# A change to a kernel

A Trainium2 kernel in Tile for eight cores. Each change is traced through the code before it is run; then its result is given, and at the end why.

## The inputs

From the reference program:

~~~python
D_MODEL = 1024
BATCH = 1
SEQ = 256
DEPTH = 1
CHUNK = 64
EPS = 1e-6
GLA_HEADS = 4
GLA_DK = 64
GLA_DV = 128
GLA_GATE_RANK = 16
GLA_GATE_TAU = 16.0
GLA_GATE_BIAS_INIT = 2.0
ATT_HEADS = 8
ATT_DH = 64
N_BACK_CHUNKS = 8
BAND_CHUNKS = N_BACK_CHUNKS + 1
REL_CLIP = 256
MASK_VALUE = -1e30
N_EXPERTS = 32
TOP_K = 4
D_FF = D_MODEL
SWIGLU_ALPHA = 1.702
SWIGLU_LIMIT = 7.0
MOE_BLOCK = 256
GLA_QK_W = GLA_HEADS * GLA_DK
GLA_V_W = GLA_HEADS * GLA_DV
ATT_W = ATT_HEADS * ATT_DH
MIX_W = GLA_V_W + ATT_W
IN_SIZES = (GLA_QK_W, GLA_QK_W, GLA_V_W, GLA_GATE_RANK, GLA_V_W, ATT_W, ATT_W, ATT_W)
IN_W = sum(IN_SIZES)
IN_SPLITS = [int(s) for s in np.cumsum(IN_SIZES)[:-1]]
kernel_name = "hybrid_gla_bandattn_moe_block"
_drawn_inputs = setup_float32
def setup_float32(seed: int = 0) -> dict:
    key = jax.random.key(0)
    ks = jax.random.split(key, 17)
    f32 = jnp.float32
    L, D = DEPTH, D_MODEL
    nrm = lambda k, shape, s: jax.random.normal(k, shape, f32) * s
    return {
        "x": nrm(ks[0], (BATCH, SEQ, D), 1.0),
        "norm1_g": 1.0 + nrm(ks[1], (L, D), 0.02),
        "w_in": nrm(ks[2], (L, D, IN_W), D ** -0.5),
        "gla_gate_up": nrm(ks[3], (L, GLA_GATE_RANK, GLA_QK_W), GLA_GATE_RANK ** -0.5),
        "gla_gate_bias": GLA_GATE_BIAS_INIT + nrm(ks[4], (L, GLA_QK_W), 0.1),
        "gla_norm_g": 1.0 + nrm(ks[5], (L, GLA_DV), 0.02),
        "q_norm_g": 1.0 + nrm(ks[6], (L, ATT_DH), 0.02),
        "k_norm_g": 1.0 + nrm(ks[7], (L, ATT_DH), 0.02),
        "rel_bias": nrm(ks[8], (L, ATT_HEADS, 2 * REL_CLIP + 1), 0.3),
        "w_out": nrm(ks[9], (L, MIX_W, D), MIX_W ** -0.5),
        "norm2_g": 1.0 + nrm(ks[10], (L, D), 0.02),
        "router_w": nrm(ks[11], (L, D, N_EXPERTS), D ** -0.5),
        "router_b": nrm(ks[12], (L, N_EXPERTS), 0.01),
        "moe_w_in": nrm(ks[13], (L, N_EXPERTS, D, 2 * D_FF), D ** -0.5),
        "moe_b_in": nrm(ks[14], (L, N_EXPERTS, 2 * D_FF), 0.01),
        "moe_w_out": nrm(ks[15], (L, N_EXPERTS, D_FF, D), D_FF ** -0.5),
        "moe_b_out": nrm(ks[16], (L, N_EXPERTS, D), 0.01),
    }
def setup_float32(seed=0):
    import zlib
    import numpy as np
    out = dict(_drawn_inputs(seed))
    spreads = {}
    factors = {'q_norm_g': 3.012,
     'k_norm_g': 8.0,
     'moe_b_in': 8.0,
     'moe_b_out': 8.0,
     'gla_norm_g': 2.912,
     'router_b': 2.815}
    for name, (base, spread) in spreads.items():
        noise = np.random.default_rng([zlib.crc32(name.encode()), seed]).standard_normal(out[name].shape)
        drawn = base * np.exp(spread * noise) if base else spread * noise
        out[name] = __import__('jax').numpy.asarray(drawn.astype(out[name].dtype))
    for name, factor in factors.items():
        out[name] = (out[name] * factor).astype(out[name].dtype)
    return out
def setup_inputs():
    return {k: jnp.asarray(v).astype(jnp.bfloat16) for k, v in setup_float32(0).items()}
~~~

## The kernel

This version passes the check below.

~~~python
import contextlib
from concourse import mybir
import concourse.bass as bass
CORES = ("core_a", "core_b", "hbm")
BF = mybir.dt.bfloat16
FP = mybir.dt.float16
F32 = mybir.dt.float32
ACT = mybir.ActivationFunctionType
ALU = mybir.AluOpType
AX = mybir.AxisListType
GROUPS = [list(range(8))]
EPS = 1e-6
NE = 4
CAP = 64
RING = 15
WARM = 12
AHEAD = 3
def input_shard_spec():
    return {
        "rel_bias": (None, CORES, None),
        "moe_w_in": (None, CORES, None, None),
        "moe_w_out": (None, CORES, None, None),
        "moe_b_in": (None, CORES, None),
        "moe_b_out": (None, CORES, None),
    }
def kernel(tc, ins, outs):
    nc = tc.nc
    V, S, G, T = nc.vector, nc.scalar, nc.gpsimd, nc.tensor
    out = outs[0]
    x = ins["x"][0]
    w_in = ins["w_in"][0]
    w_out = ins["w_out"][0]
    with contextlib.ExitStack() as es, tc.sbuf_pool(name="sb", bufs=1) as sb, tc.sbuf_pool(name="wr", bufs=RING) as wr, \
            tc.psum_pool(name="pp", bufs=8) as pp:
        def st(shape, dt, name, tag=None):
            return sb.tile(shape, dt, name=name, tag=tag or name)
        def ps(shape=(128, 512), dt=F32, name="ps"):
            return pp.tile(list(shape), dt, name=name, tag="ps")
        MA = st([128, 8, 256], FP, "MA")
        XA = st([128, 8, 256], FP, "XA")
        rf = st([128, 8, 256], FP, "rf")
        OA = st([128, 8, 256], FP, "OA")
        PIECES = [(0, 256), (512, 128), (768, 128)]
        Yp = [st([128, 8, n], FP, f"Y{col}") for col, n in PIECES]
        bufs = [MA, XA, rf, OA] + Yp
        cc = es.enter_context(tc.collective(replica_groups=GROUPS, shared_outs=[b[:] for b in bufs], sems=len(bufs)))
        recv = {id(b): s for b, s in zip(bufs, cc.sems)}
        def exchange(dst, src, **pattern):
            sem = recv[id(dst)]
            inc = cc.remote_dma_broadcast_einops(dst[:], src, remote_sem=sem, **pattern)
            cc.wait_inc(sem, inc, acquire=[dst[:]])
        def allgather(dst, src):
            exchange(dst, src, repeat="R p f -> S p R f")
        gr = st([16, 128], BF, "gr")
        S.dma_start(out=gr[0:8, :], in_=ins["norm1_g"][0].rearrange("(k p) -> k p", p=128))
        S.dma_start(out=gr[8:16, :], in_=ins["norm2_g"][0].rearrange("(k p) -> k p", p=128))
        xn = st([128, 2, 1024], BF, "xn", "A")
        for t in range(2):
            S.dma_start(out=xn[:, t, :], in_=x[128 * t:128 * t + 128, :])
        pid = nc.sync.partition_id()
        pidg = nc.gpsimd.partition_id()
        half = pid // 2
        par = pid % 2
        W = st([128, 8, 528], BF, "W", "W")
        wv = w_in.rearrange("(k p) n -> p k n", p=128)
        LR, QK, CC, OGQ = 0, 16, 144, 400
        cols = [(0, 1024 + 0 * pid, 16),
                (16, pid * 64 + 1552, 64),
                (80, pid * 64 + 2064, 64),
                (144, half * 64 + 256, 64),
                (208, pid * 64 + 512, 64),
                (272, pid * 64 + 576 - par * 128, 64),
                (336, pid * 64 + 2576, 64),
                (400, pid * 64 + 1040, 64),
                (464, half * 64, 64)]
        for d, off, n in cols:
            nc.sync.dma_start(out=W[:, :, d:d + n], in_=wv[:, :, bass.ds(off, n)])
        wo = st([128, 8, 128], BF, "wo")
        wov = w_out.rearrange("(h r p) n -> h p r n", h=2, p=64)
        for h in range(2):
            nc.sync.dma_start(out=wo[64 * h:64 * h + 64, :, :], in_=wov[h][:, :, bass.ds(pid * 128, 128)])
        xsl = st([128, 2, 128], BF, "xsl")
        pv = nc.vector.partition_id()
        V.tensor_copy(xsl[:], xn[:, :, bass.ds(pv * 128, 128)])
        ht = st([128, 2, 128], BF, "ht")
        gqk = st([128, 1], BF, "gqk")
        gn = st([64, 1], BF, "gn")
        up = st([32, 64], BF, "up")
        rw = st([128, 8, 32], BF, "rw")
        rbb = st([128, 32], BF, "rbb")
        bi = st([128, 128], BF, "bi")
        bo = st([128, 256], BF, "bo")
        rel = ins["rel_bias"][0, 0]
        halfg = pidg // 2
        wi_d = ins["moe_w_in"][0].rearrange("e (k p) n -> e p k n", p=128)
        wo_d = ins["moe_w_out"][0].rearrange("e (k p) n -> e p k n", p=128)
        chunks = {}
        last = []
        def pace(inst):
            if len(last) >= AHEAD:
                tc.add_manual_dep(inst.ins, last[-AHEAD].ins.name,
                                  mybir.DependencyInfo(mybir.DependencyClass.Sync, mybir.DependencyReason.DATA),
                                  reason="bounded weight prefetch")
            last.append(inst)
        def load_in(e, c):
            w = wr.tile([128, 8, 512], BF, name="w", tag="w")
            for h in range(2):
                pace(nc.sync.dma_start(out=w[:, :, 256 * h:256 * h + 256],
                                       in_=wi_d[e][:, :, 1024 * h + 256 * c:1024 * h + 256 * c + 256]))
            chunks[("i", e, c)] = w
        def load_out(e, h):
            w = wr.tile([128, 8, 512], BF, name="w", tag="w")
            if (e, h) == (NE - 1, 1):
                for q in range(2):
                    for kh in range(q + 1):
                        ks = slice(4 * kh, 4 * kh + 4 if q else 8)
                        pace(nc.sync.dma_start(out=w[:, ks, 256 * q:256 * q + 256],
                                               in_=wo_d[e][:, ks, 512 + 256 * q:768 + 256 * q]))
            else:
                for q in range(2):
                    pace(nc.sync.dma_start(out=w[:, 4 * q:4 * q + 4, :], in_=wo_d[e][:, 4 * q:4 * q + 4, 512 * h:512 * h + 512]))
            chunks[("o", e, h)] = w
        order = []
        for e in range(NE):
            order += [(load_in, e, c) for c in range(4)] + [(load_out, e, h) for h in range(2)]
        for f, e, c in order[:RING]:
            f(e, c)
        def sel(dst, src, pattern, base, cm, op, fill):
            G.affine_select(out=dst, in_=src, compare_op=op, fill=fill, base=base, pattern=pattern, channel_multiplier=cm)
        nc.scalar.preload_act_table_set("natural_log_exp_and_others")
        idf = st([128, 128], F32, "idf")
        G.memset(idf[:], 0.0)
        sel(idf[:], idf[:], [[-1, 128]], 0, 1, ALU.not_equal, 1.0)
        idb = st([128, 128], BF, "idb")
        V.tensor_copy(idb[:], idf[:])
        idh = st([128, 128], FP, "idh")
        V.tensor_copy(idh[:], idf[:])
        jx = st([128, 128], BF, "jx")
        G.memset(jx[:], 0.0)
        sel(jx[:], jx[:], [[1, 128]], -127, 1, ALU.not_equal, 1.0)
        um = st([128, 128], F32, "um")
        G.memset(um[:], 1.0)
        sel(um[:], um[:], [[-1, 128]], 0, 1, ALU.is_gt, 0.0)
        V.memset(um[64:128, 0:64], 0.0)
        ind = st([128, 2], F32, "ind")
        V.memset(ind[:], 0.0)
        V.memset(ind[0:64, 0:1], 1.0)
        V.memset(ind[64:128, 1:2], 1.0)
        bd = st([128, 128], BF, "bd")
        V.memset(bd[:], 0.0)
        V.memset(bd[0:64, 0:64], 1.0 / 64)
        V.memset(bd[64:128, 64:128], 1.0 / 64)
        m128 = st([128, 64], BF, "m128")
        V.memset(m128[:], 1.0 / 128)
        mcol = st([128, 1], BF, "mcol")
        V.memset(mcol[:], 1.0 / 1024)
        tri = st([128, 128], BF, "tri")
        G.memset(tri[:], 1.0)
        sel(tri[:], tri[:], [[1, 128]], 0, -1, ALU.is_gt, 0.0)
        ones = st([128, 128], BF, "ones")
        V.memset(ones[:], 1.0)
        mrow = st([128, 128], BF, "mrow")
        V.memset(mrow[:], 0.0)
        V.memset(mrow[0:1, 0:64], 1.0)
        mneg = st([128, 64], BF, "mneg")
        V.memset(mneg[:], -1e30)
        io = st([128, CAP], F32, "io")
        G.iota(io[:], pattern=[[1, CAP]], base=0, channel_multiplier=0, allow_small_or_imprecise_dtypes=True)
        with nc.allow_non_contiguous_dma(reason="small per-partition parameters"):
            G.dma_start(out=up[0:16, :], in_=ins["gla_gate_up"][0][:, bass.ds(halfg * 64, 64)])
            G.dma_start(out=up[16:17, :], in_=ins["gla_gate_bias"][0][bass.ds(halfg * 64, 64)].rearrange("(o f) -> o f", o=1))
            G.dma_start(out=gqk[0:64, :], in_=ins["q_norm_g"][0].rearrange("(p o) -> p o", o=1))
            G.dma_start(out=gqk[64:128, :], in_=ins["k_norm_g"][0].rearrange("(p o) -> p o", o=1))
            G.dma_start(out=gn[:], in_=ins["gla_norm_g"][0][bass.ds((pidg % 2) * 64, 64)].rearrange("(p o) -> p o", o=1))
            src = rel[129:129 + 128]
            G.dma_start(out=ht[:].rearrange("p a b -> p (a b)"), in_=bass.AP(tensor=src.tensor, offset=src.offset, ap=[[1, 128], [1, 256]]))
            G.dma_start(out=rw[:], in_=ins["router_w"][0].rearrange("(k p) e -> p k e", p=128))
            rsrc = ins["router_b"][0]
            G.dma_start(out=rbb[:], in_=bass.AP(tensor=rsrc.tensor, offset=rsrc.offset, ap=[[0, 128], [1, 32]]))
        G.memset(bi[:], 0.0)
        G.memset(bo[:], 0.0)
        G.dma_start(out=bi[0:16 * NE, :], in_=ins["moe_b_in"][0].rearrange("e (m f) -> (e m) f", f=128))
        G.dma_start(out=bo[0:4 * NE, :], in_=ins["moe_b_out"][0].rearrange("e (b f) -> (e b) f", f=256))
        eps = st([128, 1], F32, "eps")
        V.memset(eps[:], EPS)
        def rsqrt(dst, src, scale=1.0):
            S.activation(dst, src, ACT.Ln, bias=eps[0:dst.shape[0], :], scale=scale)
            S.activation(dst, dst, ACT.Exp, scale=-0.5)
        p = ps((128, 16), BF)
        T.transpose(p[:], gr[:], idb[0:16, 0:16])
        g12 = st([128, 16], F32, "g12")
        V.tensor_copy(g12[:], p[:])
        g1, g2f = g12[:, 0:8], g12[:, 8:16]
        junk = st([128, 1024], BF, "junk", "E")
        ss = st([128, 2], F32, "ss")
        rr = st([128, 2], F32, "rr")
        xs = st([128, 2, 1024], FP, "xs", "B")
        xT = st([128, 8, 256], FP, "xT", "C")
        for t in range(2):
            S.activation(junk[:], xn[:, t, :], ACT.Square, accum_out=ss[:, t:t + 1])
            rsqrt(rr[:, t:t + 1], ss[:, t:t + 1], 1.0 / 1024)
            V.tensor_scalar(out=xs[:, t, :], in0=xn[:, t, :], scalar1=rr[:, t:t + 1], scalar2=None, op0=ALU.mult)
            for hk in range(2):
                p = ps((128, 4, 128), FP)
                for k in range(4):
                    T.transpose(p[:, k, :], xs[:, t, (4 * hk + k) * 128:(4 * hk + k + 1) * 128], idh[:])
                V.tensor_tensor(out=xT[:, 4 * hk:4 * hk + 4, 128 * t:128 * t + 128], in0=p[:],
                                in1=g1[:, 4 * hk:4 * hk + 4].unsqueeze(2).to_broadcast([128, 4, 128]), op=ALU.mult)
        pw = ps()
        for i in range(WARM):
            T.matmul(pw[:], idh[:], xs[:, 0, 0:512], start=True, stop=True)
        def projT(c0, m):
            p = ps((m, 256))
            for k in range(8):
                T.matmul(p[:], W[:, k, c0:c0 + m], xT[:, k, :], start=(k == 0), stop=(k == 7))
            return p
        lrT = st([32, 256], FP, "lrT")
        V.memset(lrT[:], 1.0)
        p = projT(LR, 16)
        V.tensor_copy(lrT[0:16, :], p[:])
        pqk = projT(QK, 128)
        pz = ps((128, 2, 64))
        for t in range(2):
            T.matmul(pz[:, t, :], lrT[0:17, 128 * t:128 * t + 128], up[0:17, :], start=True, stop=True)
        z = st([128, 2, 64], F32, "z")
        na = st([128, 2, 64], F32, "na")
        V.tensor_copy(z[:], pz[:])
        V.scalar_tensor_tensor(out=na[:], in0=z[:], scalar=-1.0, in1=z[:], op0=ALU.mult, op1=ALU.min)
        S.activation(na[:], na[:], ACT.Exp)
        S.activation(na[:], na[:], ACT.Ln, bias=1.0)
        V.scalar_tensor_tensor(out=z[:], in0=z[:], scalar=0.0, in1=na[:], op0=ALU.min, op1=ALU.subtract)
        gqf = st([128, 1], F32, "gqf")
        V.tensor_scalar(out=gqf[0:64, :], in0=gqk[0:64, :], scalar1=0.125, scalar2=None, op0=ALU.mult)
        V.tensor_copy(gqf[64:128, :], gqk[64:128, :])
        sqb = st([128, 256], BF, "sqb")
        S.activation(sqb[:], pqk[:], ACT.Square)
        pms = ps((128, 256))
        T.matmul(pms[:], bd[:], sqb[:], start=True, stop=True)
        rq = st([128, 256], F32, "rq")
        rsqrt(rq[:], pms[:])
        qT = st([64, 256], FP, "qT")
        kT = st([64, 256], FP, "kT")
        V.scalar_tensor_tensor(out=qT[:], in0=pqk[0:64, :], scalar=gqf[0:64, :], in1=rq[0:64, :], op0=ALU.mult, op1=ALU.mult)
        V.scalar_tensor_tensor(out=kT[:], in0=pqk[64:128, :], scalar=gqf[64:128, :], in1=rq[64:128, :], op0=ALU.mult, op1=ALU.mult)
        pc_ = ps((128, 2, 256))
        for t in range(2):
            for k in range(8):
                T.matmul(pc_[:, t, :], xT[:, k, 128 * t:128 * t + 128], W[:, k, CC:CC + 256], start=(k == 0), stop=(k == 7))
        vv = st([128, 2, 192], FP, "vv")
        S.copy(vv[:], pc_[:, :, 64:256])
        pc = ps((128, 2, 64))
        pt = ps((64, 4))
        for t in range(2):
            T.matmul(pc[:, t, :], um[:], z[:, t, :], start=True, stop=True)
            T.matmul(pt[:, 2 * t:2 * t + 2], z[:, t, :], ind[:], start=True, stop=True)
        ed = st([128, 2, 64], F32, "ed")
        S.activation(ed[:], pc[:], ACT.Exp, scale=1.0 / 16)
        dec = st([64, 4], F32, "dec")
        S.activation(dec[:], pt[:], ACT.Exp, scale=1.0 / 16)
        kd = st([128, 2, 2, 64], FP, "kd")
        V.memset(kd[:], 0.0)
        for c in range(2):
            r = slice(64 * c, 64 * c + 64)
            V.tensor_tensor(out=kd[r, :, c, :], in0=pc_[r, :, 0:64], in1=ed[r, :, :], op=ALU.mult)
        pr = [None, None]
        sm = st([128, 2], F32, "sm")
        nm = st([128, 2], F32, "nm")
        for t in range(2):
            p = ps((128, 256))
            w = 128 * (t + 1)
            for kt in range(t + 1):
                T.matmul(p[:, 128 * kt:128 * kt + 128], ht[:, t - kt, :], jx[:], start=(kt == 0), stop=False)
            T.matmul(p[:, w - 64:w], mrow[:], mneg[:], start=False, stop=False)
            T.matmul(p[:, 0:w], qT[:, 128 * t:128 * t + 128], kT[:, 0:w], start=False, stop=True)
            V.tensor_reduce(out=nm[:, t:t + 1], in_=p[:, 0:w], axis=AX.X, op=ALU.max, negate=True)
            pe = st([128, w], FP, f"pe{t}")
            S.activation(pe[:], p[:, 0:w], ACT.Exp, bias=nm[:, t:t + 1], accum_out=sm[:, t:t + 1])
            pr[t] = pe
        pogq = projT(OGQ, 128)
        gqT = st([64, 256], F32, "gqT")
        S.activation(gqT[:], pogq[64:128, :], ACT.Copy, scale=0.125)
        gnf = st([64, 1], F32, "gnf")
        V.tensor_copy(gnf[:], gn[:])
        sg = st([64, 256], F32, "sg")
        V.tensor_scalar(out=sg[:], in0=pogq[0:64, :], scalar1=-1.0, scalar2=40.0, op0=ALU.mult, op1=ALU.min)
        S.activation(sg[:], sg[:], ACT.Exp)
        S.activation(sg[:], sg[:], ACT.Ln, bias=1.0)
        S.activation(sg[:], sg[:], ACT.Exp, scale=-1.0)
        V.scalar_tensor_tensor(out=sg[:], in0=pogq[0:64, :], scalar=gnf[:], in1=sg[:], op0=ALU.mult, op1=ALU.mult)
        pu = ps((64, 4, 128))
        for t in range(2):
            for c in range(2):
                T.matmul(pu[:, 2 * t + c, :], kd[:, t, c, :], vv[:, t, 0:128], start=True, stop=True)
        sf = st([64, 4, 128], F32, "sf")
        V.tensor_copy(sf[:, 0, :], pu[:, 0, :])
        for n in range(1, 4):
            V.scalar_tensor_tensor(out=sf[:, n, :], in0=sf[:, n - 1, :], scalar=dec[:, n:n + 1], in1=pu[:, n, :],
                                   op0=ALU.mult, op1=ALU.add)
        po = ps((128, 256))
        for n in range(4):
            T.matmul(po[:, 64 * n:64 * n + 64], sf[:, n, :], gqT[:, 64 * n:64 * n + 64], start=True, stop=True)
        V.reciprocal(sm[:], sm[:])
        p = ps((128, 3, 128), FP)
        for t in range(2):
            V.tensor_scalar(out=pr[t][:], in0=pr[t][:], scalar1=sm[:, t:t + 1], scalar2=None, op0=ALU.mult)
            for kt in range(t + 1):
                T.transpose(p[:, t + kt, :], pr[t][:, 128 * kt:128 * kt + 128], idh[:])
        pT = st([128, 3, 128], FP, "pT")
        V.tensor_copy(pT[:], p[:])
        mixT = st([128, 256], FP, "mixT")
        p = ps((128, 256))
        T.matmul(p[64:128, 0:128], vv[:, 0, 128:192], pT[:, 0, :], start=True, stop=True)
        T.matmul(p[64:128, 128:256], vv[:, 0, 128:192], pT[:, 1, :], start=True, stop=False)
        T.matmul(p[64:128, 128:256], vv[:, 1, 128:192], pT[:, 2, :], start=False, stop=True)
        S.copy(mixT[64:128, :], p[64:128, :])
        sqo = st([128, 256], BF, "sqo")
        S.activation(sqo[:], po[:], ACT.Square)
        pss = ps((64, 256))
        T.matmul(pss[:], m128[:], sqo[:], start=True, stop=True)
        t1 = st([64, 256], F32, "t1")
        V.tensor_tensor(out=t1[:], in0=po[0:64, :], in1=sg[:], op=ALU.mult)
        rg = st([64, 256], F32, "rg")
        rsqrt(rg[:], pss[:])
        V.tensor_tensor(out=mixT[0:64, :], in0=t1[:], in1=rg[:], op=ALU.mult)
        allgather(MA, mixT[:])
        px = ps((128, 256))
        for t in range(2):
            T.matmul(px[:, 128 * t:128 * t + 128], xsl[:, t, :], idb[:], start=(t == 0), stop=False)
        for r in range(8):
            T.matmul(px[:], wo[:, r, :], MA[:, r, :], start=False, stop=(r == 7))
        x1h = st([128, 256], FP, "x1h")
        V.tensor_copy(x1h[:], px[:])
        x1f = st([128, 256], F32, "x1f")
        S.copy(x1f[:], px[:])
        allgather(XA, x1h[:])
        x1n = st([128, 2, 128], F32, "x1n")
        p = ps((128, 2, 128))
        for t in range(2):
            T.transpose(p[:, t, :], x1f[:, 128 * t:128 * t + 128], idf[:])
        V.tensor_copy(x1n[:], p[:])
        grw = st([128, 8, 32], FP, "grw")
        V.tensor_tensor(out=grw[:], in0=rw[:], in1=g2f[:].unsqueeze(2).to_broadcast([128, 8, 32]), op=ALU.mult)
        sqx = st([128, 8, 256], BF, "sqx", "E")
        S.activation(sqx[:, 0:4, :], XA[:, 0:4, :], ACT.Square)
        V.tensor_tensor(out=sqx[:, 4:8, :], in0=XA[:, 4:8, :], in1=XA[:, 4:8, :], op=ALU.mult)
        plg = ps((128, 2, 32))
        psq = ps((128, 2))
        for t in range(2):
            for k in range(8):
                T.matmul(plg[:, t, :], XA[:, k, 128 * t:128 * t + 128], grw[:, k, :], start=(k == 0), stop=(k == 7))
        for t in range(2):
            for k in range(8):
                T.matmul(psq[:, t:t + 1], sqx[:, k, 128 * t:128 * t + 128], mcol[:], start=(k == 0), stop=(k == 7))
        r2 = st([128, 2], F32, "r2")
        rsqrt(r2[:], psq[:])
        lg = st([128, 2, 32], F32, "lg")
        m8 = st([128, 2, 8], F32, "m8")
        mk = st([128, 2, 32], BF, "mk")
        nm0 = st([128, 2], F32, "nm0")
        gt = st([128, 2, 32], F32, "gt")
        for t in range(2):
            V.scalar_tensor_tensor(out=lg[:, t, :], in0=plg[:, t, :], scalar=r2[:, t:t + 1], in1=rbb[:], op0=ALU.mult, op1=ALU.add)
            V.max(out=m8[:, t, :], in_=lg[:, t, :])
            V.tensor_scalar(out=mk[:, t, :], in0=lg[:, t, :], scalar1=m8[:, t, 3:4], scalar2=None, op0=ALU.is_ge)
        V.tensor_scalar(out=nm0[:], in0=m8[:, :, 0], scalar1=-1.0, scalar2=None, op0=ALU.mult)
        pp_ = ps((128, 2, 32))
        T.matmul(pp_[:, 0, :], tri[:], mk[:, 0, :], start=True, stop=True)
        T.matmul(pp_[:, 1, :], ones[:], mk[:, 0, :], start=True, stop=False)
        T.matmul(pp_[:, 1, :], tri[:], mk[:, 1, :], start=False, stop=True)
        pos = st([128, 2, 32], F32, "pos")
        V.tensor_scalar(out=pos[:], in0=mk[:], scalar1=-1024.0, scalar2=1024.0, op0=ALU.mult, op1=ALU.add)
        V.tensor_tensor(out=pos[:], in0=pos[:], in1=pp_[:], op=ALU.add)
        NS = NE * CAP
        pos4 = st([128, 2, NE], F32, "pos4")
        V.tensor_copy(pos4[:], pos[:, :, bass.ds(pv * NE, NE)])
        se = st([128, 2, NE, CAP], FP, "se")
        for t in range(2):
            V.tensor_tensor(out=se[:, t], in0=io[:].unsqueeze(1).to_broadcast([128, NE, CAP]),
                            in1=pos4[:, t, :].unsqueeze(2).to_broadcast([128, NE, CAP]), op=ALU.is_equal)
        H = st([128, 2, 1024], FP, "H", "B")
        for t in range(2):
            p = ps((128, 8, 128), FP)
            for k in range(8):
                T.transpose(p[:, k, :], XA[:, k, 128 * t:128 * t + 128], idh[:])
            S.activation(H[:, t, :], p[:].rearrange("p k f -> p (k f)"), ACT.Copy, scale=r2[:, t:t + 1])
        hg = st([128, 8, NS], FP, "hg", "C")
        for pq in range(2):
            for kq in range(2):
                p = ps((128, 4, 128))
                for k in range(4):
                    for t in range(2):
                        T.matmul(p[:, k, :], H[:, t, 128 * (4 * kq + k):128 * (4 * kq + k) + 128],
                                 se[:, t, 2 * pq:2 * pq + 2, :].rearrange("p e s -> p (e s)"), start=(t == 0), stop=(t == 1))
                V.tensor_tensor(out=hg[:, 4 * kq:4 * kq + 4, 128 * pq:128 * pq + 128], in0=p[:],
                                in1=g2f[:, 4 * kq:4 * kq + 4].unsqueeze(2).to_broadcast([128, 4, 128]), op=ALU.mult)
        for t in range(2):
            S.activation(gt[:, t, :], lg[:, t, :], ACT.Exp, bias=nm0[:, t:t + 1])
        V.tensor_tensor(out=gt[:], in0=gt[:], in1=mk[:], op=ALU.mult)
        gsum = st([128, 2], F32, "gsum")
        V.tensor_reduce(out=gsum[:], in_=gt[:], axis=AX.X, op=ALU.add)
        V.reciprocal(gsum[:], gsum[:])
        V.tensor_tensor(out=gt[:], in0=gt[:], in1=gsum[:].unsqueeze(2).to_broadcast([128, 2, 32]), op=ALU.mult)
        gt4 = st([128, 2, NE], F32, "gt4")
        V.tensor_copy(gt4[:], gt[:, :, bass.ds(pv * NE, NE)])
        pcn = ps((128, 32))
        for t in range(2):
            T.matmul(pcn[:], ones[:], mk[:, t, :], start=(t == 0), stop=(t == 1))
        cmx = st([128, 1], F32, "cmx")
        V.tensor_reduce(out=cmx[:], in_=pcn[:], axis=AX.X, op=ALU.max)
        cmi = st([128, 1], mybir.dt.int32, "cmi")
        V.tensor_copy(cmi[:], cmx[:])
        pfx = st([128, 2, 1024], FP, "pfx", "A")
        G.memset(pfx[:], 0.0)
        XS = 256 - CAP
        fullest = nc.values_load(cmi[0:1, 0:1], min_val=0, max_val=256)
        with tc.If(fullest > CAP):
            iox = st([128, XS], F32, "iox", "vv")
            hx = MA[:].rearrange("p r f -> p (r f)")[:, 0:8 * XS].rearrange("p (k f) -> p k f", k=8)
            sx = MA[:].rearrange("p r f -> p (r f)")[:, 8 * XS:10 * XS].rearrange("p (t f) -> p t f", t=2)
            ax = XA[:].rearrange("p r f -> p (r f)")[:, 0:8 * XS].rearrange("p (k f) -> p k f", k=8)
            G.iota(iox[:], pattern=[[1, XS]], base=CAP, channel_multiplier=0, allow_small_or_imprecise_dtypes=True)
            for e in range(NE):
                for t in range(2):
                    V.tensor_scalar(out=sx[:, t, :], in0=iox[:], scalar1=pos4[:, t, e:e + 1], scalar2=None, op0=ALU.is_equal)
                for k in range(8):
                    p = ps((128, XS))
                    for t in range(2):
                        T.matmul(p[:], H[:, t, 128 * k:128 * k + 128], sx[:, t, :], start=(t == 0), stop=(t == 1))
                    V.tensor_scalar(out=hx[:, k, :], in0=p[:], scalar1=g2f[:, k:k + 1], scalar2=None, op0=ALU.mult)
                for t in range(2):
                    V.tensor_scalar(out=sx[:, t, :], in0=sx[:, t, :], scalar1=gt4[:, t, e:e + 1], scalar2=None, op0=ALU.mult)
                sxT = st([64, 3, 2, 128], FP, "sxT", "sgt")
                for b in range(3):
                    p = ps((64, 2, 128), FP)
                    for t in range(2):
                        T.transpose(p[:, t, :], sx[:, t, 64 * b:64 * b + 64], idh[:])
                    V.tensor_copy(sxT[:, b, :, :], p[:])
                for c in range(4):
                    wx = st([128, 8, 512], BF, "wx", "W")
                    for h in range(2):
                        G.dma_start(out=wx[:, :, 256 * h:256 * h + 256], in_=wi_d[e][:, :, 1024 * h + 256 * c:1024 * h + 256 * c + 256])
                    for m in range(2):
                        pq = []
                        for h in range(2):
                            p = ps((128, XS))
                            row = 16 * e + 8 * h + 2 * c + m
                            T.matmul(p[:], bi[:], idb[:, row:row + 1].to_broadcast([128, XS]), start=True, stop=False)
                            for k in range(8):
                                T.matmul(p[:], wx[:, k, 256 * h + 128 * m:256 * h + 128 * m + 128], hx[:, k, :], start=False, stop=(k == 7))
                            pq.append(p)
                        gs2 = st([128, 2, XS], F32, "gs2", "sg3")
                        gx, sx_ = gs2[:, 0, :], gs2[:, 1, :]
                        lx = st([128, XS], F32, "lx", "rq")
                        V.tensor_scalar(out=gx, in0=pq[0][:], scalar1=7.0, scalar2=None, op0=ALU.min)
                        S.activation(sx_, gx, ACT.Sigmoid, scale=1.702)
                        V.tensor_scalar(out=lx[:], in0=pq[1][:], scalar1=7.0, scalar2=-7.0, op0=ALU.min, op1=ALU.max)
                        V.scalar_tensor_tensor(out=lx[:], in0=lx[:], scalar=1.0, in1=gx, op0=ALU.add, op1=ALU.mult)
                        V.tensor_tensor(out=ax[:, 2 * c + m, :], in0=lx[:], in1=sx_, op=ALU.mult)
                for h in range(2):
                    wx = st([128, 8, 512], BF, "wx", "W")
                    G.dma_start(out=wx[:], in_=wo_d[e][:, :, 512 * h:512 * h + 512])
                    yx = st([64, 3, 512], FP, "yx", "E")
                    for b in range(3):
                        p = ps((64, 512))
                        for q in range(2):
                            row = 4 * e + 2 * h + q
                            T.matmul(p[:, 256 * q:256 * q + 256], idb[:, row:row + 1].to_broadcast([128, 64]), bo[:], start=(q == 0), stop=False)
                        for k in range(8):
                            T.matmul(p[:], ax[:, k, 64 * b:64 * b + 64], wx[:, k, :], start=False, stop=(k == 7))
                        S.copy(yx[:, b, :], p[:])
                    for t in range(2):
                        p = ps((128, 512))
                        for b in range(3):
                            T.matmul(p[:], sxT[:, b, t, :], yx[:, b, :], start=(b == 0), stop=(b == 2))
                        d = pfx[:, t, 512 * h:512 * h + 512]
                        V.tensor_tensor(out=d, in0=d, in1=p[:], op=ALU.add)
        sgt = st([128, 2, NE - 1, 2, CAP], FP, "sgt")
        for t in range(2):
            for dup in range(2):
                V.tensor_tensor(out=sgt[:, t, :, dup, :], in0=se[:, t, 0:NE - 1, :],
                                in1=gt4[:, t, 0:NE - 1].unsqueeze(2).to_broadcast([128, NE - 1, CAP]), op=ALU.mult)
        sT = st([128, NE - 1, 2, 128], FP, "sT")
        p = ps((128, NE - 1, 2, 128), FP)
        for e in range(NE - 1):
            for t in range(2):
                T.transpose(p[:, e, t, :], sgt[:, t, e, :, :].rearrange("p d s -> p (d s)"), idh[:])
        V.tensor_copy(sT[:], p[:])
        W2 = st([128, 4096], FP, "W2", "W")
        sT3 = W2[:, 0:2048].rearrange("p (r t f) -> p r t f", r=8, t=2)
        for t in range(2):
            sg3 = sb.tile([128, 8, 2, CAP], FP, name="sg3", tag="sg3")
            V.tensor_tensor(out=sg3[:, :, 0, :], in0=io[:].unsqueeze(1).to_broadcast([128, 8, CAP]),
                            in1=pos[:, t, NE - 1::NE].unsqueeze(2).to_broadcast([128, 8, CAP]), op=ALU.is_equal)
            V.tensor_tensor(out=sg3[:, :, 0, :], in0=sg3[:, :, 0, :],
                            in1=gt[:, t, NE - 1::NE].unsqueeze(2).to_broadcast([128, 8, CAP]), op=ALU.mult)
            G.tensor_copy(sg3[:, :, 1, :], sg3[:, :, 0, :])
            p = ps((128, 8, 128), FP)
            for r in range(8):
                T.transpose(p[:, r, :], sg3[:, r, :, :].rearrange("p d s -> p (d s)"), idh[:])
            V.tensor_copy(sT3[:, :, t, :], p[:])
        for f, e, c in order[RING:]:
            f(e, c)
        y = W2[:, 2048:2048 + 512 * (NE - 1)].rearrange("p (e h f) -> p e h f", e=NE - 1, h=2)
        pf = st([128, 2048], FP, "pf", "E")
        def expert_in(e):
            act = sb.tile([128, 8, CAP], FP, name="act", tag="act", bufs=2)
            for c in range(4):
                w = chunks[("i", e, c)]
                p = ps((128, 4, CAP))
                for m in range(4):
                    row = 16 * e + (8 if m >= 2 else 0) + 2 * c + m % 2
                    T.matmul(p[:, m, :], bi[:], idb[:, row:row + 1].to_broadcast([128, CAP]), start=True, stop=False)
                    for k in range(8):
                        T.matmul(p[:, m, :], w[:, k, 128 * m:128 * m + 128], hg[:, k, CAP * e:CAP * e + CAP], start=False, stop=(k == 7))
                gl = sb.tile([128, 2, CAP], F32, name="gl", tag="gl", bufs=2)
                sg_ = sb.tile([128, 2, CAP], F32, name="sg_", tag="sg_", bufs=2)
                ln = sb.tile([128, 2, CAP], F32, name="ln", tag="ln", bufs=2)
                V.tensor_scalar(out=gl[:], in0=p[:, 0:2, :], scalar1=7.0, scalar2=None, op0=ALU.min)
                S.activation(sg_[:], gl[:], ACT.Sigmoid, scale=1.702)
                V.tensor_scalar(out=ln[:], in0=p[:, 2:4, :], scalar1=7.0, scalar2=-7.0, op0=ALU.min, op1=ALU.max)
                V.scalar_tensor_tensor(out=ln[:], in0=ln[:], scalar=1.0, in1=gl[:], op0=ALU.add, op1=ALU.mult)
                V.tensor_tensor(out=act[:, 2 * c:2 * c + 2, :], in0=ln[:], in1=sg_[:], op=ALU.mult)
            return act
        def expert_out(e, act, w, c0, n, col, dst):
            p = ps((128, n))
            for j in range(2):
                row, f = 4 * e + (col + n * j) // 256, (col + n * j) % 256
                T.matmul(p[64 * j:64 * j + 64, :], idb[:, row:row + 1].to_broadcast([128, CAP]), bo[:, f:f + n], start=True, stop=False)
            for k in range(8):
                for j in range(2):
                    T.matmul(p[64 * j:64 * j + 64, :], act[:, k, :], w[:, k, c0 + n * j:c0 + n * j + n], start=False, stop=(k == 7))
            S.copy(dst, p[:])
        for e in range(NE - 1):
            act = expert_in(e)
            for h in range(2):
                expert_out(e, act, chunks[("o", e, h)], 0, 256, 512 * h, y[:, e, h, :])
        pfv = pf[:].rearrange("p (s t c) -> p t s c", s=8, t=2)
        for h in range(2):
            pj = [ps((128, 2, 256)) for j in range(2)]
            for t in range(2):
                for e in range(NE - 1):
                    for j in range(2):
                        T.matmul(pj[j][:, t, :], sT[64 * j:64 * j + 64, e, t, :], y[64 * j:64 * j + 64, e, h, :],
                                 start=(e == 0), stop=(e == NE - 2))
            for j in range(2):
                xv = pfx[:, :, 512 * h + 256 * j:512 * h + 256 * j + 256].rearrange("p t (s c) -> p t s c", c=128)
                V.tensor_tensor(out=pfv[:, :, 4 * h + 2 * j:4 * h + 2 * j + 2, :], in0=pj[j][:].rearrange("p t (s c) -> p t s c", c=128),
                                in1=xv, op=ALU.add)
        exchange(rf, pf[:].rearrange("p (s f) -> p s f", s=8), rearrange="R p S f -> S p R f")
        act = expert_in(NE - 1)
        p = ps((128, 256))
        for r in range(8):
            T.matmul(p[:], idh[:], rf[:, r, :], start=(r == 0), stop=(r == 7))
        ob = st([128, 256], FP, "ob")
        V.tensor_tensor(out=ob[:], in0=p[:], in1=x1n[:].rearrange("p t c -> p (t c)"), op=ALU.add)
        allgather(OA, ob[:])
        OAv = OA[:].rearrange("p r (t c) -> p t r c", t=2)
        e = NE - 1
        ot = st([128, 2, 1024], BF, "ot", "A")
        pieces = [(0, 256, 0, chunks[("o", e, 0)], 0), (512, 128, 256, chunks[("o", e, 1)], 0), (768, 128, 384, chunks[("o", e, 1)], 256)]
        for (col, n, o, w, c0), Y in zip(pieces, Yp):
            yt = st([128, n], FP, f"yt{o}")
            expert_out(e, act, w, c0, n, col, yt[:])
            allgather(Y, yt[:])
            if col < 768:
                pw = ps((128, n))
                for i in range(WARM):
                    T.matmul(pw[:], idh[:], yt[:], start=True, stop=True)
        for (col, n, o, w, c0), Y in zip(pieces, Yp):
            pj = [ps((128, 2, n)) for j in range(2)]
            for j in range(2):
                T.matmul(pj[j][:], idh[:], OAv[:, :, (col + n * j) // 128:(col + n * j + n) // 128, :], start=True, stop=False)
            for t in range(2):
                for r in range(8):
                    for j in range(2):
                        T.matmul(pj[j][:, t, :], sT3[64 * j:64 * j + 64, r, t, :], Y[64 * j:64 * j + 64, r, :], start=False, stop=(t == 1 and r == 7))
            V.tensor_copy(ot[:, :, col:col + n], pj[0][:])
            S.copy(ot[:, :, col + n:col + 2 * n], pj[1][:])
            nc.sync.dma_start(out=out[0].rearrange("(t p) c -> p t c", t=2)[:, :, col:col + 2 * n], in_=ot[:, :, col:col + 2 * n])
~~~

## The check

Each version is built for the chip and then run in the instruction-level simulator with its race detector on. The run must end, and the outputs must be finite and agree with the reference within bounds. A version can fail by a data race, a semaphore race, a deadlock, NaN or inf, wrong values, a read of memory that it has not written, or a refusal by the build. The simulator fills memory that was never written with NaN and refuses most reads of bytes that still belong to an earlier tile. Tile gives a tile its slot at its first write; tiles of one tag take their slots in the order in which the code first writes them, while other ready work may be reordered; a deadlock over slots is found when the kernel is built.

## Change 1, to the kernel above

~~~diff
--- before.py
+++ after.py
@@ -40,13 +40,15 @@
         XA = st([128, 8, 256], FP, "XA")
         rf = st([128, 8, 256], FP, "rf")
         OA = st([128, 8, 256], FP, "OA")
-        PIECES = [(0, 256), (512, 128), (768, 128)]
-        Yp = [st([128, 8, n], FP, f"Y{col}") for col, n in PIECES]
+        PIECES = [(256 * i, 128) for i in range(4)]
+        YA = st([128, 4, 8, 128], FP, "YA")
+        Yp = [YA[:, i] for i in range(4)]
+        YX = YA[:, 0:2].rearrange("p a r f -> p (a r f)").rearrange("p (r f) -> p r f", r=8)
         bufs = [MA, XA, rf, OA] + Yp
-        cc = es.enter_context(tc.collective(replica_groups=GROUPS, shared_outs=[b[:] for b in bufs], sems=len(bufs)))
+        cc = es.enter_context(tc.collective(replica_groups=GROUPS, shared_outs=[b[:] for b in bufs], sems=len(bufs) + 1))
         recv = {id(b): s for b, s in zip(bufs, cc.sems)}
-        def exchange(dst, src, **pattern):
-            sem = recv[id(dst)]
+        def exchange(dst, src, sem=None, **pattern):
+            sem = sem or recv[id(dst)]
             inc = cc.remote_dma_broadcast_einops(dst[:], src, remote_sem=sem, **pattern)
             cc.wait_inc(sem, inc, acquire=[dst[:]])
         def allgather(dst, src):
@@ -409,11 +411,11 @@
         V.tensor_reduce(out=cmx[:], in_=pcn[:], axis=AX.X, op=ALU.max)
         cmi = st([128, 1], mybir.dt.int32, "cmi")
         V.tensor_copy(cmi[:], cmx[:])
-        pfx = st([128, 2, 1024], FP, "pfx", "A")
-        G.memset(pfx[:], 0.0)
+        pfx = st([128, 8, 2, 128], FP, "pfx", "A")
         XS = 256 - CAP
         fullest = nc.values_load(cmi[0:1, 0:1], min_val=0, max_val=256)
         with tc.If(fullest > CAP):
+            G.memset(pfx[:], 0.0)
             iox = st([128, XS], F32, "iox", "vv")
             hx = MA[:].rearrange("p r f -> p (r f)")[:, 0:8 * XS].rearrange("p (k f) -> p k f", k=8)
             sx = MA[:].rearrange("p r f -> p (r f)")[:, 8 * XS:10 * XS].rearrange("p (t f) -> p t f", t=2)
@@ -472,35 +474,16 @@
                         p = ps((128, 512))
                         for b in range(3):
                             T.matmul(p[:], sxT[:, b, t, :], yx[:, b, :], start=(b == 0), stop=(b == 2))
-                        d = pfx[:, t, 512 * h:512 * h + 512]
-                        V.tensor_tensor(out=d, in0=d, in1=p[:], op=ALU.add)
-        sgt = st([128, 2, NE - 1, 2, CAP], FP, "sgt")
-        for t in range(2):
-            for dup in range(2):
-                V.tensor_tensor(out=sgt[:, t, :, dup, :], in0=se[:, t, 0:NE - 1, :],
-                                in1=gt4[:, t, 0:NE - 1].unsqueeze(2).to_broadcast([128, NE - 1, CAP]), op=ALU.mult)
-        sT = st([128, NE - 1, 2, 128], FP, "sT")
-        p = ps((128, NE - 1, 2, 128), FP)
-        for e in range(NE - 1):
-            for t in range(2):
-                T.transpose(p[:, e, t, :], sgt[:, t, e, :, :].rearrange("p d s -> p (d s)"), idh[:])
-        V.tensor_copy(sT[:], p[:])
-        W2 = st([128, 4096], FP, "W2", "W")
-        sT3 = W2[:, 0:2048].rearrange("p (r t f) -> p r t f", r=8, t=2)
-        for t in range(2):
-            sg3 = sb.tile([128, 8, 2, CAP], FP, name="sg3", tag="sg3")
-            V.tensor_tensor(out=sg3[:, :, 0, :], in0=io[:].unsqueeze(1).to_broadcast([128, 8, CAP]),
-                            in1=pos[:, t, NE - 1::NE].unsqueeze(2).to_broadcast([128, 8, CAP]), op=ALU.is_equal)
-            V.tensor_tensor(out=sg3[:, :, 0, :], in0=sg3[:, :, 0, :],
-                            in1=gt[:, t, NE - 1::NE].unsqueeze(2).to_broadcast([128, 8, CAP]), op=ALU.mult)
-            G.tensor_copy(sg3[:, :, 1, :], sg3[:, :, 0, :])
-            p = ps((128, 8, 128), FP)
+                        d = pfx[:, 4 * h:4 * h + 4, t, :]
+                        V.tensor_tensor(out=d, in0=d, in1=p[:].rearrange("p (s c) -> p s c", c=128), op=ALU.add)
+            exchange(YX, pfx[:].rearrange("p s t c -> p s (t c)"), sem=cc.sems[len(bufs)], rearrange="R p S f -> S p R f")
+            p = ps((128, 256))
             for r in range(8):
-                T.transpose(p[:, r, :], sg3[:, r, :, :].rearrange("p d s -> p (d s)"), idh[:])
-            V.tensor_copy(sT3[:, :, t, :], p[:])
+                T.matmul(p[:], idh[:], YX[:, r, :], start=(r == 0), stop=(r == 7))
+            xf = x1n[:].rearrange("p t c -> p (t c)")
+            V.tensor_tensor(out=xf, in0=xf, in1=p[:], op=ALU.add)
         for f, e, c in order[RING:]:
             f(e, c)
-        y = W2[:, 2048:2048 + 512 * (NE - 1)].rearrange("p (e h f) -> p e h f", e=NE - 1, h=2)
         pf = st([128, 2048], FP, "pf", "E")
         def expert_in(e):
             act = sb.tile([128, 8, CAP], FP, name="act", tag="act", bufs=2)
@@ -530,10 +513,36 @@
                 for j in range(2):
                     T.matmul(p[64 * j:64 * j + 64, :], act[:, k, :], w[:, k, c0 + n * j:c0 + n * j + n], start=False, stop=(k == 7))
             S.copy(dst, p[:])
-        for e in range(NE - 1):
-            act = expert_in(e)
+        for i in range(NE - 1):
+            act = expert_in(i)
+            if i == 0:
+                sgt = st([128, 2, NE - 1, 2, CAP], FP, "sgt")
+                for t in range(2):
+                    for dup in range(2):
+                        V.tensor_tensor(out=sgt[:, t, :, dup, :], in0=se[:, t, 0:NE - 1, :],
+                                        in1=gt4[:, t, 0:NE - 1].unsqueeze(2).to_broadcast([128, NE - 1, CAP]), op=ALU.mult)
+                sT = st([128, NE - 1, 2, 128], FP, "sT")
+                p = ps((128, NE - 1, 2, 128), FP)
+                for e in range(NE - 1):
+                    for t in range(2):
+                        T.transpose(p[:, e, t, :], sgt[:, t, e, :, :].rearrange("p d s -> p (d s)"), idh[:])
+                V.tensor_copy(sT[:], p[:])
+                W2 = st([128, 4096], FP, "W2", "W")
+                sT3 = W2[:, 0:2048].rearrange("p (r t f) -> p r t f", r=8, t=2)
+                y = W2[:, 2048:2048 + 512 * (NE - 1)].rearrange("p (e h f) -> p e h f", e=NE - 1, h=2)
+                for t in range(2):
+                    sg3 = sb.tile([128, 8, 2, CAP], FP, name="sg3", tag="sg3")
+                    V.tensor_tensor(out=sg3[:, :, 0, :], in0=io[:].unsqueeze(1).to_broadcast([128, 8, CAP]),
+                                    in1=pos[:, t, NE - 1::NE].unsqueeze(2).to_broadcast([128, 8, CAP]), op=ALU.is_equal)
+                    V.tensor_tensor(out=sg3[:, :, 0, :], in0=sg3[:, :, 0, :],
+                                    in1=gt[:, t, NE - 1::NE].unsqueeze(2).to_broadcast([128, 8, CAP]), op=ALU.mult)
+                    G.tensor_copy(sg3[:, :, 1, :], sg3[:, :, 0, :])
+                    p = ps((128, 8, 128), FP)
+                    for r in range(8):
+                        T.transpose(p[:, r, :], sg3[:, r, :, :].rearrange("p d s -> p (d s)"), idh[:])
+                    V.tensor_copy(sT3[:, :, t, :], p[:])
             for h in range(2):
-                expert_out(e, act, chunks[("o", e, h)], 0, 256, 512 * h, y[:, e, h, :])
+                expert_out(i, act, chunks[("o", i, h)], 0, 256, 512 * h, y[:, i, h, :])
         pfv = pf[:].rearrange("p (s t c) -> p t s c", s=8, t=2)
         for h in range(2):
             pj = [ps((128, 2, 256)) for j in range(2)]
@@ -543,9 +552,11 @@
                         T.matmul(pj[j][:, t, :], sT[64 * j:64 * j + 64, e, t, :], y[64 * j:64 * j + 64, e, h, :],
                                  start=(e == 0), stop=(e == NE - 2))
             for j in range(2):
-                xv = pfx[:, :, 512 * h + 256 * j:512 * h + 256 * j + 256].rearrange("p t (s c) -> p t s c", c=128)
-                V.tensor_tensor(out=pfv[:, :, 4 * h + 2 * j:4 * h + 2 * j + 2, :], in0=pj[j][:].rearrange("p t (s c) -> p t s c", c=128),
-                                in1=xv, op=ALU.add)
+                d, src = pfv[:, :, 4 * h + 2 * j:4 * h + 2 * j + 2, :], pj[j][:].rearrange("p t (s c) -> p t s c", c=128)
+                if j:
+                    S.copy(d, src)
+                else:
+                    V.tensor_copy(d, src)
         exchange(rf, pf[:].rearrange("p (s f) -> p s f", s=8), rearrange="R p S f -> S p R f")
         act = expert_in(NE - 1)
         p = ps((128, 256))
@@ -557,15 +568,11 @@
         OAv = OA[:].rearrange("p r (t c) -> p t r c", t=2)
         e = NE - 1
         ot = st([128, 2, 1024], BF, "ot", "A")
-        pieces = [(0, 256, 0, chunks[("o", e, 0)], 0), (512, 128, 256, chunks[("o", e, 1)], 0), (768, 128, 384, chunks[("o", e, 1)], 256)]
+        pieces = [(col, n, col, chunks[("o", e, col // 512)], col % 512) for col, n in PIECES]
         for (col, n, o, w, c0), Y in zip(pieces, Yp):
             yt = st([128, n], FP, f"yt{o}")
             expert_out(e, act, w, c0, n, col, yt[:])
             allgather(Y, yt[:])
-            if col < 768:
-                pw = ps((128, n))
-                for i in range(WARM):
-                    T.matmul(pw[:], idh[:], yt[:], start=True, stop=True)
         for (col, n, o, w, c0), Y in zip(pieces, Yp):
             pj = [ps((128, 2, n)) for j in range(2)]
             for j in range(2):
~~~

### Trace

1. Hunks in order.
 - Receive buffers: `PIECES` becomes four pieces (0,128), (256,128), (512,128), (768,128). One tile `YA` [128,4,8,128] replaces three. `Yp` are its slices, and `YX` views its first two slices as [128,8,256]. There is one extra semaphore, and `exchange` takes an optional `sem`.
 - `pfx` (tag "A") becomes [128,8,2,128], and its memset moves into the `If`.
 - End of the `If`: the overflow sum lands in the new layout, is exchanged into `YX` on `cc.sems[len(bufs)]`, reduced on TensorE and added to `x1n`.
 - Building of `sgt`, `sT`, `W2`, `sT3`, `sg3` and `y` moves into the first expert trip, after `expert_in(0)`.
 - `pf` is now filled by plain copies, VectorE for j=0 and ScalarE for j=1.
 - The tail uses four pieces, `yt0/256/512/768`, and the warm matmuls between pieces go.

2. Buffers and names. Old Y bytes per partition: 8·256·2 + 2·(8·128·2) = 8192. `YA`: 4·8·128·2 = 8192. The old `yt` tiles took 512+256+256 = 1024, and four of 256 make 1024. `pfx` stays at 4096. There is no growth.
 `YX`: `YA[:, 0:2]` is 2·8·128 = 2048 contiguous elements, split as r=8, f=256. The split is exact and stays in each partition's row.
 `Yp[i]` is an access pattern rather than a tile. `b[:]`, `dst[:]` and `Y[64*j:..., r, :]` index it again, as the kernel already indexes views such as `sT3` and `y`. Its id is stable because the `Yp` list keeps it alive.

3. Semaphores. `bufs` has 4+4 = 8 entries, `sems` = 9, and `zip` stops at 8, so indices 0 to 7 belong to buffers and index 8 is spare. The overflow exchange alone uses index 8. Could its wait be met by another transfer's increments? Each other call passes `sem=None` and takes `recv[id(dst)]`, giving one semaphore per destination. For `YX`, `sem or recv[...]` does not look up the missing id as long as the semaphore object is truthy; nothing printed says otherwise. Two transfers never share a semaphore, so the partial-count hazard that the Trainium skill's DMA page describes for shared semaphores does not arise.

4. Can one core enter the `If` and another not? `fullest` comes from `cmx`, the maximum over all 32 columns of `pcn`, which sums `mk` over all 256 tokens. `mk` derives from `XA`, gathered identically on every core, and from unsharded `router_w`, `router_b` and `norm2_g`. After the gather into `XA`, `pv` enters only in `pos4` and `gt4`. All eight cores take the same branch, so nobody waits for a missing sender. With 256·4/32 = 32 tokens per expert on average and a small router bias, a load above 64 is improbable for these inputs, so the branch is probably skipped.

5. Skipped branch: is any byte read unwritten? `pfx` is read only by the accumulation and the exchange, both in the `If`; the old reader `xv` is gone. `YX` is read only in the `If`. `x1n` is written earlier by `V.tensor_copy(x1n[:], p[:])` and stays valid without the addition. Tag "A" goes `xn`, `pfx`, `ot`; tiles used only inside the `If`, such as `wx` and `yx`, already share tags with outside tiles in this way. Closed.

6. Taken branch: values. For h=1, t=0, `pfx[:, 4:8, 0, :]` is [128,4,128], and the PSUM tile of 512 columns becomes [128,4,128]. Column 512+128·s lands at shard 4+s, matching the old `(s t c)` order of `pf`. The exchange source is [128,8,256], the same shape as `pf`'s, with the same pattern. Eight identity matmuls sum the ranks into `p`, which is added in place to fp32 `x1n` viewed as (t c). Later `ob` adds `x1n`, so the overflow is counted once: the main `pf` no longer contains it.

7. Suspicion: a peer could send `Y` piece 0 into `YA` while this core still reads `YX`. In the code, a peer issues the `rf` exchange, then `allgather(OA, ob[:])`, then the first `Y` gather. `ob` needs `rf` from all eight cores, and this core's `pf` comes from TensorE work after the `If`, whose `YX` matmuls precede it. The Trainium skill's TensorE page states that MATMULs start and complete in program order, so this core's `rf` send follows its `YX` reads. What remains is whether a peer's `Y` send stays behind its `OA` send: `yt0` itself does not depend on `rf`. The printed code shows no data edge there, and the helper's internals are left out. This matters only in the taken branch, which step 4 makes improbable. It stays a small residual risk.

8. Moved block. In trip i=0, `expert_in(0)` reads `hg`, `bi`, `idb` and weights, none built in the block. Then `sgt`, `sT`, `W2`, `y` and `sT3` are made before `expert_out(0, ...)` writes `y[:, 0, h, :]`. Trips 1 and 2 reuse `y`. The inner `for e` would overwrite a loop variable named `e`, but the outer one is now `i` and every use after it is `i`. `y` occupies 2048..3584 of `W2`'s 4096. First-write orders remain: "W": `W`, `wx`, `W2`; "sgt": `sxT`, `sgt`; "sg3": `gs2`, `sg3`, `sg3`; "E": `junk`, `sqx`, `yx`, then `pf`. The sources `se`, `gt4`, `pos`, `gt` and `io` have no later writer. Closed.

9. Could the weight ring deadlock? 24 chunks, 15 slots, nine later loads issued before `expert_in(0)` as before. Chunk 15 needs chunk 0's slot, freed by `expert_in(0)`, which needs only early chunks and `hg`. `expert_in` no longer waits behind the moved block. No cycle.

10. `pf` copies. For h=1, j=1 the destination is `pfv[:, :, 6:8, :]`, shape [128,2,2,128], and the source has the same shape. ScalarE and VectorE may both read PSUM and write fp16 SBUF. `pj[0]` and `pj[1]` are separate 2 KiB tiles, hence separate banks, so the two readers do not collide. All eight shards get written: 0-1, 2-3, 4-5, 6-7.

11. Tail by hand. i=0: col 0, chunk ("o",3,0), c0=0; bias row 12, f=0 then 128; weights 0:128 and 128:256. i=1: col 256, c0=256, row 13. i=2: col 512, chunk ("o",3,1), c0=0, row 14. i=3: col 768, c0=256, row 15. That covers 1024 columns once. Each gathers [128,128] into `YA[:, i]`, [128,8,128]. `OAv[:, :, 0:1, :]` through `7:8` supply 256 values to `pj` of [128,2,128], one bank. The identity matmul starts the whole tile and the `Y` matmuls follow with `start=False`, so bits are cleared once per bank.

12. PSUM slots. The final loop makes eight `pj` tiles against eight buffers. All four `expert_out` tiles come earlier and are freed by `S.copy`, independent of remote data. Every core can therefore send all pieces before any `pj` must complete. Removing `pw` drops unread results and its reads of `yt`.

13. Weighing. No certain failure was found. The riskiest new access is `YX` sharing bytes with `Y` pieces 0 and 1; `ob`'s dependence on `rf`, ahead of the `Y` gathers, largely closes it, and the branch is probably not taken. Whether the collective helper accepts slices of one tile and an exchange inside the `If` is not shown. The forecast is a pass.

Verdict before the run: it passes the check (chance of passing: 77 in 100).

### Result

The version passed the check.

## Why change 1 passed

A near version read memory that it had not written, or went out of bounds:

~~~text
concourse.bass_interp.WorkerFailure: Worker process crashed during simulation: 1 (exit code 1), 2 (exit code 1), 3 (exit code 1), 4 (exit code 1), 5 (exit code 1), 6 (exit code 1), 7 (exit code 1), 8 (exit code 1)
Worker 1 raised RuntimeError: Attempt to read data for sbuf tensor W2_2379 (id: 232) accessed memory that's potentially conflicting with
- W_121 (line 36, id: 13)
(The other workers' errors are in this exception's `raised`, and on stderr.)
~~~

From that version to this one:

~~~diff
--- before.py
+++ after.py
@@ -514,7 +514,7 @@
                     T.matmul(p[64 * j:64 * j + 64, :], act[:, k, :], w[:, k, c0 + n * j:c0 + n * j + n], start=False, stop=(k == 7))
             S.copy(dst, p[:])
-        for e in range(NE - 1):
-            act = expert_in(e)
-            if e == 0:
+        for i in range(NE - 1):
+            act = expert_in(i)
+            if i == 0:
                 sgt = st([128, 2, NE - 1, 2, CAP], FP, "sgt")
                 for t in range(2):
@@ -543,5 +543,5 @@
                     V.tensor_copy(sT3[:, :, t, :], p[:])
             for h in range(2):
-                expert_out(e, act, chunks[("o", e, h)], 0, 256, 512 * h, y[:, e, h, :])
+                expert_out(i, act, chunks[("o", i, h)], 0, 256, 512 * h, y[:, i, h, :])
         pfv = pf[:].rearrange("p (s t c) -> p t s c", s=8, t=2)
         for h in range(2):
~~~

The easiest place to break was the move of the `sgt`/`sT`/`W2` block into the first expert trip. That block contains its own `for e in range(NE - 1)`, and Python leaves `e` at 2 when it ends.

In the near version the outer loop was also named `e`. Trip 0 therefore went on to `expert_out(e, act, chunks[("o", e, h)], ..., y[:, e, h, :])` with e = 2. Trips 1 and 2 wrote `y[:, 1]` and `y[:, 2]`, so `y[:, 0]`, elements 2048 to 2560 of `W2`, was never written. The combine loop still reads it through `y[64 * j:64 * j + 64, e, h, :]` with e = 0.

`W2` has tag "W", whose earlier tiles are `W` and, inside the `If`, `wx`. The message names `W2_2379` and `W_121`; it does not name the reading instruction. `sT3`, the only other part of `W2` that is read outside `y`, is written whole, so the reader is this matmul. The rule that bytes still belonging to an earlier tile may not be read comes from the check.

The passing version's `for i in range(NE - 1)` and `expert_out(i, act, chunks[("o", i, h)], ..., y[:, i, h, :])` keep the index, so all three slices are written. In the kernel before the change, the inner `for e` stood outside the expert loop, which protected it there.

On a chip. No chip run of this version is shown, and a pass in the simulator leaves that open.

The trace in hindsight. The forecast was right. Step 8 decided it: "The inner `for e` would overwrite a loop variable named `e`, but the outer one is now `i`". The near version's failure confirms that this was the live risk.

One step is false: step 12 calls the four `expert_out` tiles of the tail "independent of remote data". All PSUM tiles share the tag "ps", so these are first written after the tile that sums `rf`, and their matmuls queue on TensorE behind matmuls that wait for `rf` from every core. Its conclusion stands, because no core's `rf` send waits for a `Y` piece.

Step 7 missed the same order when it said that `yt0` does not depend on `rf`. There is no data edge, but a peer's `yt0` still follows its receipt of `rf` from every core. The tag "ps" also puts the `pj` tiles behind `pf` after the tile of the `YX` sum, and the `If` is scheduled as one unit, so each core's `rf` send follows its `YX` reads. Step 13's "largely closes it" therefore holds, whatever the order of a peer's `OA` and `Y` sends. Step 13 left open whether the helper accepts slices of one tile, and step 3 whether the semaphore object is truthy. The pass settles the slices for the `Y` gathers. It settles the semaphore object too: the body of the `If` is traced when the kernel is built, taken or not, and a falsy `sem` would have led to a lookup of `YX` in `recv`, which has no such key. The run does not show whether the overflow branch executed, so the exchange into `YX` may not have been exercised.

To carry over. When a block is moved inside a loop, check every loop variable that the block binds against the names the rest of the outer body uses, and confirm that each slice of a buffer read later is still written.
